# A change to a kernel

A Trainium2 kernel in raw Bass. Each change is traced through the code before it is run; then its result is given, and at the end why.

## The inputs

From the reference program:

~~~python
D_MODEL = 1024
BATCH = 1
SEQ = 512
DEPTH = 1
MEM_TOKENS = 256
EPS = 1e-6
MLA_HEADS = 8
MLA_NOPE = 64
MLA_ROPE = 32
MLA_V = 64
MLA_Q_RANK = 256
MLA_KV_RANK = 128
ROPE_BASE = 10000.0
Q_BLOCK = 128
HY_WIDTH = D_MODEL - MLA_HEADS * MLA_V
HY_ORDER = 2
HY_DIRS = 2
HY_BANDS = 16
HY_EMB = 1 + 2 * HY_BANDS
HY_FFN = 64
HY_TARGET = 1e-2
HY_FAST_PCT = 0.3
HY_SLOW_PCT = 1.5
OFF_Q = 0
OFF_KV = OFF_Q + MLA_Q_RANK
OFF_KR = OFF_KV + MLA_KV_RANK
OFF_HY = OFF_KR + MLA_ROPE
IN_COLS = OFF_HY + 3 * HY_WIDTH
MEM_HEADS = 4
MEM_HEAD_DIM = D_MODEL // MEM_HEADS
N_GROUPS = 4
EXPERTS_PER_GROUP = 8
TOP_K_IN_GROUP = 2
D_EXPERT = 256
DEPTH_2 = 2
GRID_W = 64
CTX_LEN = 256
N_MIXERS = 2
NORM_EPS = 1e-6
N_HEADS = 16
N_KV_HEADS = 4
HEAD_DIM = D_MODEL // N_HEADS
KV_GROUP = N_HEADS // N_KV_HEADS
ROPE_THETA = 10000.0
ROPE_PAIRS = HEAD_DIM // 4
RWKV_HEAD = 64
RWKV_HEADS = D_MODEL // RWKV_HEAD
DECAY_LORA = 64
ICLR_LORA = 64
GATE_LORA = 128
GN_EPS = 64e-5
def setup_inputs(seed=0):
    out = dict(first_inputs(seed))
    for name, value in second_inputs(seed + 1).items():
        if name != "x":
            out[name + "_2"] = value
    return out
def setup_inputs(seed=0):
    import zlib
    import numpy as np
    out = dict(_drawn_inputs(seed))
    spreads = {}
    factors = {'rwkv_k_k_2': 4.469, 'rwkv_ln_g_2': 4.489, 'rwkv_ln_b_2': 4.151}
    for name, (base, spread) in spreads.items():
        noise = np.random.default_rng([zlib.crc32(name.encode()), seed]).standard_normal(out[name].shape)
        drawn = base * np.exp(spread * noise) if base else spread * noise
        out[name] = __import__('jax').numpy.asarray(drawn.astype(out[name].dtype))
    for name, factor in factors.items():
        out[name] = (out[name] * factor).astype(out[name].dtype)
    return out
~~~

## The kernel

This version passes the check below. Parts that the changes do not touch are left out, as marked.

~~~python
from contextlib import ExitStack
import numpy as np
import concourse.bass as bass
from concourse import mybir
from concourse.alu_op_type import AluOpType as ALU
F32R = mybir.dt.float32r
F32 = mybir.dt.float32
U32 = mybir.dt.uint32
ACT = mybir.ActivationFunctionType
AX = mybir.AxisListType.X
P = 128
D = 1024
KC = D // P
T = 512
C = 256
TC = T + C
EPS = 1e-6
BANK = 512
SLAB = 2048
# ... lines 20 to 27 left out
QH, KVH, HD = 16, 4, 64
# ... lines 29 to 33 left out
    at, out = 0, {}
# ... lines 35 to 45 left out
    at, out = 0, {}
# ... lines 47 to 56 left out
TCOL, NTAB = table_columns()
# ... lines 58 to 121 left out
OVER = 8
PAIRS = [pair for j in range(OVER) for pair in ((False, 2 * j), (False, 2 * j + 1), (True, j))]
# ... lines 124 to 127 left out
    at = {}
# ... lines 129 to 155 left out
SLABS, RING_SLABS, NSLAB = slab_layout()
def pack_slabs(a):
    wall = np.zeros((NSLAB, P, SLAB), np.float32)
# ... lines 159 to 224 left out
    def put(name, x, at=0):
# ... lines 226 to 230 left out
    for name, src in [("mix_g", "mix_norm_g"), ("qn_g", "q_norm_g"), ("kvn_g", "kv_norm_g"), ("aout_g", "attn_out_g"),
                      ("hyout_g", "hy_out_g"), ("cross_g", "cross_norm_g"), ("mem_g", "mem_norm_g"),
                      ("ffn_g", "ffn_norm_g"), ("conv_b", "hy_conv_b"), ("hb1", "hy_b1"), ("hb2", "hy_b2"),
                      ("k_k", "rwkv_k_k_2"), ("k_a", "rwkv_k_a_2"),
                      ("ln_g", "rwkv_ln_g_2"), ("ln_b", "rwkv_ln_b_2")]:
# ... lines 236 to 263 left out
        self.m, self.eng, self.name = m, eng, name
        self.step, self.steps = m.sem(f"{name}_step"), 0
# ... lines 266 to 268 left out
    def next_step(self):
        self.steps += 1
        return self.steps
    def nth(self, what, n=1):
        self.counts[what] = self.counts.get(what, 0) + n
        return self.counts[what]
    def next_bank(self, n=1):
        if n == 2 and self.bank_at % 8 == 7:
            self.bank_at += 1
        b = self.bank_at % 8
        self.bank_at += n
        self.bank_full, self.bank_free = self.m.bank_full[b], self.m.bank_free[b]
        self.bank_free2 = self.m.bank_free[(b + 1) % 8]
        self.bank_frees = [(self.m.bank_free[b + i], self.freed[b + i]) for i in range(n) if self.freed[b + i]]
        self.filled[b] += 1
        for i in range(n):
            self.freed[b + i] += 1
        self.fill = self.filled[b]
        self.read_out = self.m.bank_free[b], self.freed[b]
        return self.m.psum[:, b * BANK:(b + n) * BANK]
# ... lines 289 to 297 left out
class Mem:
    def __init__(self, nc, ctx):
        self.nc, self.ctx, self.sems = nc, ctx, {}
    def sem(self, name):
        if name not in self.sems:
            self.sems[name] = self.ctx.enter_context(self.nc.semaphore(name))
        return self.sems[name]
    def sb(self, name, shape):
        return self.ctx.enter_context(self.nc.sbuf_tensor(name, shape, F32))
# ... lines 307 to 309 left out
    def at(self, off, *shape, parts=P):
        n = int(np.prod(shape))
        assert off + n <= ARENA, (off, shape)
        v = self.arena[0:parts, off:off + n]
        if len(shape) == 2:
            v = v.rearrange("p (a b) -> p a b", a=shape[0])
        if len(shape) == 3:
            v = v.rearrange("p (a b c) -> p a b c", a=shape[0], b=shape[1])
        return v
# ... lines 319 to 322 left out
    def vec(self, name, i=0, n=1, parts=P):
        c = VCOL[name][0] + i
        return self.vecs[0:parts, c:c + n]
    def tab(self, name, i=0, n=None, parts=P):
        c, w = TCOL[name]
        return self.tabs[0:parts, c + i:c + i + (w if n is None else n)]
ARENA = 34624
HIGH = ARENA - SLOTS * SLAB - 832
NX, NC_ = (0, T), (T, C)
def matmuls(L, out, pairs):
    for i, (a, b) in enumerate(pairs):
        last = L.eng.matmul(out, a, b, start=(i == 0), stop=(i == len(pairs) - 1))
    return last
def split_matmuls(L, m, out, terms, ready=None):
    for i, (a_hi, a_lo, b_hi, b_lo) in enumerate(terms):
        if ready is not None:
            L.eng.wait_ge(m.sem(ready), L.nth(ready))
        L.eng.matmul(out, a_hi, b_hi, start=(i == 0), stop=False)
        L.eng.matmul(out, a_hi, b_lo, start=False, stop=False)
        last = L.eng.matmul(out, a_lo, b_hi, start=False, stop=(i == len(terms) - 1))
    return last
# ... lines 344 to 370 stand in the diff
    for c in range(n):
        L.eng.activation(sq(c), src(c), ACT.Square).then_inc(m.sem("squares"), 1)
        L.eng.wait_ge(m.sem("squares"), L.nth("squares"))
    w = sq(0).shape[1]
    ps = L.next_bank()
    L.eng.wait_ge(L.bank_full, L.fill)
    if root_used:
        L.eng.wait_ge(m.sem("root_used"), L.nth("root_used"))
    L.eng.activation(m.root[:, :w], ps[:, :w], ACT.Sqrt, bias=m.tab(eps), scale=1.0 / (n * P)).then_inc(L.step, 1)
    L.eng.wait_ge(L.step, L.next_step())
# ... lines 381 to 387 stand in the diff
    L.eng.reciprocal(m.root[:, :w], m.root[:, :w]).then_inc(L.step, 1)
    L.eng.wait_ge(L.step, L.next_step())
# ... lines 390 to 398 stand in the diff
def ready_matmuls(L, m, out, pairs, what="chunk_ready"):
    for i, (a, b) in enumerate(pairs):
        L.eng.wait_ge(m.sem(what), L.nth(what))
        last = L.eng.matmul(out, a, b, start=(i == 0), stop=(i == len(pairs) - 1))
    return last
def project_tensor(L, m, name, rhs, groups, kc=KC, cols=256, n=None, ready=0):
    for i in range(len(SLABS[name]) if n is None else n):
        w = L.next_slab(name, i)
        L.eng.wait_ge(L.landed, L.landings)
        for t in range(cols // P):
            for lo, wd in groups:
# ... lines 410 to 413 left out
                if i == t == 0 and ready > 0:
                    ready -= 1
                    ready_matmuls(L, m, ps[:, :wd], pairs).then_inc(L.bank_full, 1)
                else:
                    matmuls(L, ps[:, :wd], pairs).then_inc(L.bank_full, 1)
        L.eng.drain().then_inc(m.sem("slab_used"), 1)
        for first, last in guests(name, i):
# ... lines 421 to 441 left out
def pair_attention_tensor(L, m, A):
    steps = pair_steps(A)
    n, turned = len(steps), {}
    for i in range(n + 2):
        if i < n:
# ... lines 447 to 451 left out
            for lo, w in A.spans:
                for half, (ps, full) in enumerate(banks):
                    last = matmuls(L, ps[:, lo:lo + w], A.score(*steps[i], half, lo, w))
                    if lo + w == A.keys:
                        last.then_inc(full, 1)
# ... lines 457 to 558 left out
    def __init__(self, m, pairs, qts, keys, at, score, value, out, side_by_side=True):
# ... lines 560 to 710 left out
        self.sums = m.at(26136, 4, HW)
# ... lines 712 to 740 left out
def chunk(t, lo=0, n=None):
    return lambda c: t[:, c, lo:(t.shape[2] if n is None else lo + n)]
def gains(m, name, at=0):
# ... lines 744 to 751 left out
    ps = L.next_bank()
    for bank_free, count in L.bank_frees:
        L.eng.wait_ge(bank_free, count)
    matmuls(L, ps, [(w[:, k * P:(k + 1) * P], h(k)) for k in range(KC)]).then_inc(L.bank_full, 1)
    ps = L.next_bank()
    for bank_free, count in L.bank_frees:
# ... lines 758 to 764 left out
    ps = L.next_bank()
    for bank_free, count in L.bank_frees:
# ... lines 767 to 791 left out
        ps = L.next_bank()
# ... lines 793 to 800 left out
    ps = L.next_bank()
# ... lines 802 to 812 left out
        ps = L.next_bank()
# ... lines 814 to 845 left out
        ps = L.next_bank()
# ... lines 847 to 874 left out
        ps = L.next_bank()
        for bank_free, count in L.bank_frees:
# ... lines 877 to 879 left out
        ps = L.next_bank()
        for bank_free, count in L.bank_frees:
# ... lines 882 to 886 left out
    L.eng.wait_ge(m.sem("root_used"), L.nth("root_used"))
# ... lines 888 to 892 left out
        ps = L.next_bank()
# ... lines 894 to 900 left out
        ps = L.next_bank()
# ... lines 902 to 909 left out
    L.eng.sem_inc(m.sem("root_used"), 1)
# ... lines 911 to 915 left out
        ps = L.next_bank()
# ... lines 917 to 920 left out
        ps = L.next_bank()
# ... lines 922 to 943 left out
        ps = L.next_bank()
        for bank_free, count in L.bank_frees:
# ... lines 946 to 951 left out
def turn_scalar(L, m, dst):
    for d in range(4):
        ps = L.next_bank()
        L.eng.wait_ge(L.bank_full, L.fill)
        out, src = dst(d, ps)
# ... lines 957 to 961 left out
    ps = L.next_bank()
    for bank_free, count in L.bank_frees:
# ... lines 964 to 966 left out
    ps = L.next_bank()
# ... lines 968 to 1027 left out
        for part, even, odd in ((even_part, tabs.even_c, tabs.odd_c), (odd_part, tabs.even_s, tabs.odd_s)):
# ... lines 1029 to 1035 left out
        for part in range(2):
# ... lines 1037 to 1045 left out
        for part in range(2):
# ... lines 1047 to 1062 left out
def inverse0_tensor(L, m, B):
    banks = []
    for g in range(2):
        L.eng.wait_ge(m.sem("products"), L.nth("products"))
        sr, dr, si, di = [B.y[:, 4 * g + i, :] for i in range(4)]
        for t in range(4):
# ... lines 1069 to 1073 left out
            ps, full = banks[t]
# ... lines 1075 to 1079 left out
def inverse1_tensor(L, m, B):
    L.even_bank()
    banks = []
    for g in range(2):
        L.eng.wait_ge(m.sem("products"), L.nth("products"))
        sr, dr, si, di = [B.y[:, 4 * g + i, :] for i in range(4)]
        for c in range(4):
# ... lines 1087 to 1091 left out
            ps, full = banks[c]
# ... lines 1093 to 1129 left out
        ps = L.next_bank()
# ... lines 1131 to 1135 left out
    for part in range(2):
        L.next_bank()
        copied, even = L.read_out, B.even[:, 2 * g + part, :]
        ps = L.next_bank()
# ... lines 1140 to 1173 left out
def product_vector(L, m, B, order):
    first = halves_vector(L, m, B, 0)
# ... lines 1176 to 1194 left out
        ps = L.next_bank()
# ... lines 1196 to 1209 left out
        ps = L.next_bank(2)
# ... lines 1211 to 1237 left out
def add_to_x(L, m, col=None, lo=0, w=T):
# ... lines 1239 to 1257 left out
        for first, last in guests("mv", i):
# ... lines 1259 to 1263 left out
    norm_scalar(L, m, chunk(m.x), chunk(B.h), KC, root_used=True)
    for i in range(4):
        read_banks(L, 2, odd, lambda g, ps: L.eng.activation(B.mk[:, 2 * i + g, :], ps[:, :C], ACT.Copy))
        for first, last in guests("mk", i):
# ... lines 1268 to 1270 left out
        for first, last in guests("mv", i):
# ... lines 1272 to 1275 left out
    L.eng.sem_inc(m.sem("root_used"), 1)
# ... lines 1277 to 1280 left out
        for first, last in guests("mk", i):
# ... lines 1282 to 1284 left out
        for first, last in guests("mv", i):
# ... lines 1286 to 1292 left out
    ps = L.next_bank()
    for bank_free, count in L.bank_frees:
        L.eng.wait_ge(bank_free, count)
    for t in range(4):
        last = matmuls(L, ps[:, t * 36:(t + 1) * 36], [(B.h[:, k, t * P:(t + 1) * P], w[:, k * 36:(k + 1) * 36])
                                                       for k in range(KC)])
# ... lines 1299 to 1312 left out
    ps = L.next_bank()
    for bank_free, count in L.bank_frees:
# ... lines 1315 to 1347 left out
def route_vector(L, m, B):
# ... lines 1349 to 1351 left out
    ps = L.next_bank()
# ... lines 1353 to 1402 left out
    for i, src in enumerate((p1, x)):
        e.tensor_reduce(B.weights[:, i, :], src.rearrange("p (a b) -> p a b", a=4), AX, ALU.add).then_inc(L.step, 1)
# ... lines 1405 to 1408 left out
    ps = L.next_bank()
# ... lines 1410 to 1419 left out
    e.tensor_tensor_scan(ends, m.tab("ones", 0, 32), over, 0.0, ALU.mult, ALU.add).then_inc(L.step, 1)
    L.eng.wait_ge(L.step, L.next_step())
    e.tensor_tensor(base, ends, over, ALU.subtract).then_inc(L.step, 1)
# ... lines 1423 to 1451 left out
    at = row[:, 32:80].rearrange("p (a b) -> p a b", a=16)
# ... lines 1453 to 1460 left out
    at = 6 * (i % 2) + PART.index((which, part))
# ... lines 1462 to 1464 left out
    at = P * (n + (16 if over else 0))
    return slice(at, at + P)
def moe_weights_sync(sp, m, B, wall, i, parts):
    over, n = PAIRS[i]
    for which, part in parts:
        slab, at = pair_slab(B, i, which, part)
        if i >= 2:
            if part < 2:
                sp.wait_ge(m.sem("pair_hidden"), i - 1)
# ... lines 1474 to 1480 stand in the diff
    moe_weights_sync(sp, m, B, wall, 1, PART)
    for i in range(2, NPAIR):
        if not PAIRS[i][0]:
            moe_weights_sync(sp, m, B, wall, i, PART)
def moe_pool(L, m, B, wall):
# ... lines 1486 to 1496 left out
    most = P * (SLABS["moe"][-1] + 1) - 1
    for i in range(-2, NPAIR):
        late = i + 2 < NPAIR and PAIRS[i + 2][0]
        if late:
            v = PAIRS[i + 2][1]
            L.eng.wait_ge(m.sem("pair_hidden"), i + 1)
            for which, part in PART[:4]:
# ... lines 1504 to 1510 stand in the diff
            L.eng.dma_start(m.moe_out[pair_rows(i), :], B.y_out[i % 2]).then_inc(m.sem(f"pair_stored{i % 2}"), 16)
        if late:
            for which, part in PART[4:]:
# ... lines 1514 to 1520 stand in the diff
        for w in range(2):
# ... lines 1522 to 1529 stand in the diff
        ps = L.next_bank()
        for bank_free, count in L.bank_frees:
            L.eng.wait_ge(bank_free, count)
        for c in range(4):
            at = (4 * half + c) * P
            last = L.eng.transpose(ps[:, c * P:(c + 1) * P], B.hg[i % 2][:, at:at + P], m.tab("ident"))
        last.then_inc(L.bank_full, 1)
def pair_first_tensor(L, m, B, i):
    L.eng.wait_ge(m.sem("pair_turned_low"), i + 1)
    L.eng.wait_ge(m.sem("pair_turned_high"), i + 1)
    ps = L.next_bank()
    for bank_free, count in L.bank_frees:
        L.eng.wait_ge(bank_free, count)
    for k in range(KC):
        for which in range(2):
            slab, at = pair_slab(B, i, which, k // 4)
# ... lines 1546 to 1553 left out
    ps = L.next_bank()
    for bank_free, count in L.bank_frees:
        L.eng.wait_ge(bank_free, count)
    for k in range(2):
        last = L.eng.transpose(ps[:, k * P:(k + 1) * P], B.hidden[i % 2][:, k * P:(k + 1) * P], m.tab("ident"))
    last.then_inc(L.bank_full, 1)
def pair_down_tensor(L, m, B, i):
    L.eng.wait_ge(m.sem("hidden_turned"), i + 1)
    for half in range(2):
        ps = L.next_bank()
        for bank_free, count in L.bank_frees:
            L.eng.wait_ge(bank_free, count)
        for k in range(2):
            for which in range(2):
                slab, at = pair_slab(B, i, which, 2)
# ... lines 1569 to 1603 left out
    ps = L.next_bank()
# ... lines 1605 to 1610 left out
def moe_scalar(L, m, B):
# ... lines 1612 to 1616 left out
    for i in range(NPAIR + 1):
# ... lines 1618 to 1636 left out
        if i < NPAIR:
            ps = L.next_bank()
            L.eng.wait_ge(L.bank_full, L.fill)
            L.eng.activation(B.hidden_t[i % 2], ps[:, 0:256].rearrange("p (a b) -> p a b", b=P), ACT.Copy).then_inc(m.sem("hidden_turned"), 1)
# ... lines 1641 to 1646 left out
    ps = L.next_bank()
# ... lines 1648 to 1692 left out
BOTH = [NX, NC_]
XCH, ALLCH = T // CH, TC // CH
MASK = {"before": (0, 1), "upto": (2, 3)}
class Block2:
    def __init__(self, m):
# ... lines 1698 to 1701 left out
        self.att, self.catt = [PairAttention(
# ... lines 1703 to 1705 left out
            lambda a, half, kt, part, at=at: self.v[:, at // P + kt, a // 2 * HD:(a // 2 + 1) * HD],
# ... lines 1707 to 1709 left out
        self.sq = m.at(16896, 2, TC)
        self.root2 = m.at(18432, 2, TC)
        self.rot = m.at(19968, T)
        self.gate = m.at(6144, 2, TC)
        self.hidden = m.at(7680, 4, TC).rearrange("p (a b) c -> p a b c", a=2)
        self.hidden_low = m.rounded("ffn_hidden_low", 7680, 2, 2, TC)
# ... lines 1716 to 1722 stand in the diff
        self.pr = m.at(18432, KC, T)
        self.tw = m.at(30720, TC)
        self.ta = m.at(31488, TC)
# ... lines 1726 to 1728 left out
        at = [4096]
# ... lines 1730 to 1742 left out
        at[0] = 32768
# ... lines 1744 to 1754 left out
    ps = L.next_bank()
    for bank_free, count in L.bank_frees:
# ... lines 1757 to 1767 left out
        ps = L.next_bank()
        for bank_free, count in L.bank_frees:
# ... lines 1770 to 1774 left out
def mod_scalar(L, m, first, last):
    ps = L.next_bank()
    L.eng.wait_ge(L.bank_full, L.fill)
    L.eng.activation(mod_row(m, L.mods), ps[:, :256], ACT.Copy).then_inc(L.step, 1)
# ... lines 1779 to 1785 left out
def mod_vector(L, m, first, last):
    L.next_bank()
    L.mods += 1
    for n in range(L.mods - 1 - (not first), L.mods - (not last)):
        ps = L.next_bank()
        L.eng.wait_ge(L.bank_full, L.fill)
        i, s = divmod(n, 24)
        L.eng.tensor_tensor(m.mods[i][:, 4 * s:4 * s + 4].rearrange("p (a b) -> p a b", b=2),
                            ps[:, :4].rearrange("p (a b) -> p a b", b=2),
                            bcast(m.vec("mod_b", 48 * i + 2 * s, 2), 2), ALU.add).then_inc(L.step, 1)
        L.eng.wait_ge(L.step, L.next_step())
        L.eng.sem_inc(L.bank_free, 1)
def mod_gains_vector(L, m, i, n):
    mod = m.mods[i].rearrange("p (a b) -> p a b", b=2)
    src = mod[:, 8 * (3 * n + 1):8 * (3 * n + 2), :]
    dst = m.modg[:, 16 * n:16 * n + 16].rearrange("p (a b) -> p a b", b=2)
    L.eng.tensor_scalar(dst, src, 1.0, None, ALU.add).then_inc(L.step, 1)
    L.eng.wait_ge(L.step, L.next_step())
    L.eng.tensor_tensor(dst, dst, bcast(m.vec(("n1_g", "n2_g")[n], 8 * i, 8), 2), ALU.mult).then_inc(L.step, 1)
# ... lines 1805 to 1827 stand in the diff
def qkv_tensor(L, m, B):
    for c in range(CHUNKS + 2):
        if c < CHUNKS:
# ... lines 1831 to 1833 left out
            for lo, wd in BOTH:
# ... lines 1835 to 1838 left out
                if c == 0:
                    ready_matmuls(L, m, ps[:, :wd], pairs).then_inc(L.bank_full, 1)
                else:
                    matmuls(L, ps[:, :wd], pairs).then_inc(L.bank_full, 1)
# ... lines 1843 to 1854 left out
        if 1 <= c <= CHUNKS:
            L.eng.wait_ge(m.sem("squares"), L.nth("squares"))
# ... lines 1857 to 1862 left out
        if c >= 2:
# ... lines 1864 to 1867 left out
            L.eng.matmul(ps, m.tab("swap16"), head_chunk(B, c - 2)[:, 0:T], start=True, stop=True).then_inc(L.bank_full, 1)
def qkv_scalar(L, m, B):
    for c in range(CHUNKS + 2):
        if c < CHUNKS:
# ... lines 1872 to 1874 left out
            L.eng.activation(head_chunk(B, c)[:, T:TC], ps[:, :C], ACT.Copy).then_inc(L.step, 1)
# ... lines 1876 to 1879 left out
        if 1 <= c <= CHUNKS:
            i = c - 1
            L.eng.wait_ge(m.sem("projected"), L.nth("projected"))
            L.eng.activation(B.sq[:, i % 2, :], head_chunk(B, i), ACT.Square).then_inc(m.sem("squares"), 1)
            L.eng.wait_ge(m.sem("squares"), L.nth("squares"))
            ps = L.next_bank(2)
            L.eng.wait_ge(L.bank_full, L.fill)
            if i >= 2:
                L.eng.wait_ge(m.sem("root_used"), L.nth("root_used"))
            L.eng.activation(B.root2[:, i % 2, :], ps[:, :TC], ACT.Sqrt, bias=m.tab("eps"), scale=1.0 / HD).then_inc(L.step, 1)
# ... lines 1890 to 1892 left out
            L.eng.sem_inc(m.sem("root"), 1)
# ... lines 1894 to 1896 left out
    L.eng.wait_ge(m.sem("root_used"), L.nth("root_used", 2))
def qkv_vector(L, m, B):
    L.eng.tensor_scalar(m.vec("q_gain"), m.vec("q_gain"), HD ** -0.5, None, ALU.mult).then_inc(L.step, 1)
    L.eng.wait_ge(L.step, L.next_step())
    L.eng.wait_ge(m.sem("rope_ax"), L.nth("rope_ax", 16))
    for c in range(CHUNKS + 2):
# ... lines 1903 to 1911 left out
        if 1 <= c <= CHUNKS:
            x = head_chunk(B, c - 1)
            L.next_bank(2)
            L.eng.wait_ge(m.sem("root"), L.nth("root"))
            r = B.root2[:, (c - 1) % 2, :]
            L.eng.reciprocal(r, r).then_inc(L.step, 1)
            L.eng.wait_ge(L.step, L.next_step())
            L.eng.scalar_tensor_tensor(x, x, m.vec("q_gain" if c - 1 < KC else "k_gain"), r, ALU.mult, ALU.mult).then_inc(m.sem("root_used"), 1)
            L.eng.wait_ge(m.sem("root_used"), L.nth("root_used"))
# ... lines 1921 to 1933 left out
def gated_add(L, m, i, part):
    def add(c, g, ps):
        w = BOTH[g][1]
# ... lines 1937 to 1962 stand in the diff
        for bank_free, count in L.bank_frees:
            L.eng.wait_ge(bank_free, count)
        pairs = [(w[:, at + k * P:at + (k + 1) * P], B.lp[:, k, lo:lo + wd]) for k in range(KC)]
        if i == 0:
            ready_matmuls(L, m, ps[:, :wd], pairs).then_inc(L.bank_full, 1)
        else:
            matmuls(L, ps[:, :wd], pairs).then_inc(L.bank_full, 1)
# ... lines 1970 to 1978 left out
def squares_tensor(L, hh, pairs, n=TT):
    ps = L.next_bank()
    for bank_free, count in L.bank_frees:
# ... lines 1982 to 1987 left out
def feats_tensor(L, p, pairs, n=TT):
    ps = L.next_bank()
    for bank_free, count in L.bank_frees:
# ... lines 1991 to 1997 left out
    lo, hi = tiles
    ps = L.next_bank()
    for bank_free, count in L.bank_frees:
        L.eng.wait_ge(bank_free, count)
    for t in range(lo, hi):
        last = L.eng.transpose(ps[:, (t - lo) * P:(t - lo + 1) * P], src[:, t * P:(t + 1) * P], m.tab("ident"))
# ... lines 2004 to 2010 left out
    ps = L.next_bank()
    for bank_free, count in L.bank_frees:
# ... lines 2013 to 2020 left out
    ps = L.next_bank()
    for bank_free, count in L.bank_frees:
# ... lines 2023 to 2059 left out
        last = L.eng.matmul(ps[:, 2 * t:2 * t + 2], src[:, t * P:(t + 1) * P], m.tab("heads64")[:, 0:P:CH], start=True, stop=True)
# ... lines 2061 to 2063 left out
        last = L.eng.matmul(ps[:, t * P:(t + 1) * P], src[:, t * P:(t + 1) * P], m.tab("ident"), start=True, stop=True)
# ... lines 2065 to 2067 left out
    ps = L.next_bank()
    for bank_free, count in L.bank_frees:
# ... lines 2070 to 2072 left out
    ps = L.next_bank()
# ... lines 2074 to 2076 left out
def removal_inverse_vector(L, m, B, u):
    L.next_bank()
    root = m.stat[:, 0:ALLCH]
# ... lines 2080 to 2090 left out
    ps = L.next_bank(2)
    for bank_free, count in L.bank_frees:
# ... lines 2093 to 2376 left out
def unit_vector(L, m, B, u, before, done, after):
# ... lines 2378 to 2392 left out
    first, upto = MASK["before"][d], MASK["upto"][d]
# ... lines 2394 to 2492 left out
def readout_root_scalar(L, m, B):
    ps = L.next_bank()
    L.eng.wait_ge(L.bank_full, L.fill)
    L.eng.activation(m.stat[:, ALLCH:ALLCH + XCH], ps[:, 0:XCH], ACT.Sqrt, bias=m.tab("gn_eps"),
                     scale=1.0 / 64).then_inc(L.bank_free, 1)
    L.next_bank()
def readout_inverse_vector(L, m, B):
    L.next_bank()
    root = m.stat[:, ALLCH:ALLCH + XCH]
# ... lines 2502 to 2524 left out
def readout_scale_vector(L, m, B, u, bonus):
    e = L.eng
    b = B.ua[:, 0:T]
    ps, full, fill, free, with_bonus = bonus
# ... lines 2529 to 2534 left out
def readout_vector(L, m, B, u, terms):
# ... lines 2536 to 2543 left out
    L.eng.wait_ge(*L.read_out)
# ... lines 2545 to 2597 left out
def build(nc, a):
    with ExitStack() as ctx:
# ... lines 2600 to 2611 left out
        m.modg = m.sb("modg", [P, 32])
        m.one_less_ka = m.sb("one_less_ka", [P, 8])
        m.tot, m.mid = [m.sb(n, [P, ALLCH])[:, :] for n in ("chunk_total", "chunk_middle")]
        m.ecol = [m.sb(f"chunk_carry{d}", [P, ALLCH])[:, :] for d in range(2)]
        m.modg, m.root, m.one_less_ka = [t[:, :] for t in (m.modg, m.root, m.one_less_ka)]
        m.arena_place = -(-nc.sbuf_base // 32) * 32
# ... lines 2618 to 2625 stand in the diff
        m.high = m.rounded("slab_high", HIGH, SLOTS, SLAB)
        m.filters = [nc.dram_tensor(f"filters{i}", (P, 8 * HW), F32).ap() for i in range(2)]
        m.moe_rows = nc.dram_tensor("moe_rows", (P * NPAIR, D), F32).ap()
        m.moe_out = nc.dram_tensor("moe_out", (P * NPAIR, D), F32).ap()
        B, R = Block1(m), Block2(m)
        wall = a["wall"]
        block = ctx.enter_context(nc.Block())
        @block.sync
        def _(sp):
            sp.dma_start(m.x[:, 0:KC // 2, :], a["x"][:, 0:KC // 2, :]).then_inc(m.sem("x_landed"), 16)
            for n in range(RING_SLABS):
                if n == SLABS["mq"][0]:
                    sp.wait_ge(m.sem("rows_zeroed"), 32)
                    sp.wait_ge(m.sem("room_for_mem"), 1)
                    moe_weights_sync(sp, m, B, wall, 0, PART[:5])
                if n >= SLOTS:
                    sp.wait_ge(m.sem("slab_used"), n - SLOTS + 1)
                sp.dma_start(m.ring[:, n % SLOTS, :], wall[n]).then_inc(m.slab_landed[n % SLOTS], 16)
# ... lines 2644 to 2646 left out
        def _(pool):
            L = Lane(m, pool, "pool")
            load = lambda dst, src, what: pool.dma_start(dst, src).then_inc(m.sem(what), 16)
            tab = lambda name, n: a["tabs"][:, TCOL[name][0]:TCOL[name][0] + n]
# ... lines 2651 to 2670 left out
            L.eng.wait_ge(m.sem("room_for_mem"), L.nth("room_for_mem"))
            load(B.mem, a["mem"], "mem_landed")
# ... lines 2673 to 2681 stand in the diff
            pool.dma_start(spill[:, :, TC:2 * TC], R.pv).then_inc(m.sem("spilled"), 16)
            L.eng.wait_ge(m.sem("r_ready"), L.nth("r_ready"))
            pool.dma_start(spill[:, :, 2 * TC:2 * TC + T], R.pr).then_inc(m.sem("spilled"), 16)
            pool.wait_ge(m.sem("spilled"), 48)
            load(R.masks, tab("masks", 1024), "wkv_tables")
            load(R.eye, tab("eye", 64), "wkv_tables")
# ... lines 2688 to 2695 left out
        def _(pe):
# ... lines 2697 to 2737 left out
            for i in range(2):
# ... lines 2739 to 2741 left out
                if i == 0:
# ... lines 2743 to 2748 left out
                        pe.wait_ge(m.sem("scalar_stage_done"), L.nth("scalar_stage_done"))
                    project_tensor(L, m, "wo0", chunk(R.o), BOTH)
# ... lines 2751 to 2758 stand in the diff
                        pe.wait_ge(m.sem("scalar_stage_done"), L.nth("scalar_stage_done"))
                    w = L.next_slab("lora1")
                    L.eng.wait_ge(L.landed, L.landings)
                    for part in range(2):
                        lora_tensor(L, m, R, w, part * D, BOTH)
# ... lines 2764 to 2797 left out
        def _(act):
# ... lines 2799 to 2814 left out
            act.activation(m.cond[:, :, 0:2], m.vec("cond", 0, 16).rearrange("p (a b) -> p a b", b=2), ACT.Silu).then_inc(m.sem("cond"), 1)
# ... lines 2816 to 2842 left out
            norm_scalar(L, m, chunk(m.x), chunk(B.h), KC)
# ... lines 2844 to 2850 stand in the diff
                    qkv_scalar(L, m, R)
                    act.sem_inc(m.sem("scalar_stage_done"), 1)
# ... lines 2853 to 2857 left out
                    for s in range(4):
                        read_banks(L, 4, never, None)
                        for first, last in guests("wo0", s):
                            mod_scalar(L, m, first, last)
# ... lines 2862 to 2884 stand in the diff
                    act.wait_ge(m.sem("vector_stage_done"), L.nth("vector_stage_done"))
                    recurrence_scalar(L, m, R)
                    act.sem_inc(m.sem("scalar_stage_done"), 1)
                    act.wait_ge(m.sem("vector_stage_done"), L.nth("vector_stage_done"))
                    read_banks(L, 8, never, None)
# ... lines 2890 to 2896 stand in the diff
                act.sem_inc(m.sem("scalar_stage_done"), 1)
                act.wait_ge(m.sem("vector_stage_done"), L.nth("vector_stage_done"))
            norm_scalar(L, m, chunk(m.x), chunk(R.h, 0, T), KC)
# ... lines 2900 to 2902 left out
        def _(dve):
# ... lines 2904 to 2955 left out
            for i in range(2):
# ... lines 2957 to 2960 left out
                if i == 0:
# ... lines 2962 to 2971 left out
                    for s in range(4):
                        read_banks(L, 4, always, lambda g, ps: add2(2 * s + g // 2, g % 2, ps))
                        for first, last in guests("wo0", s):
                            mod_vector(L, m, first, last)
# ... lines 2976 to 2986 stand in the diff
                                mod_vector(L, m, first, last)
                        dve.sem_inc(m.sem("vector_stage_done"), 1)
                        dve.wait_ge(m.sem("scalar_stage_done"), L.nth("scalar_stage_done"))
                        if which == 3:
# ... lines 2991 to 3030 left out
~~~

## The check

Each version is built for the chip and then run in the instruction-level simulator with its race detector on. The run must end, and the outputs must be finite and agree with the reference within bounds. A version can fail by a data race, a semaphore race, a deadlock, NaN or inf, wrong values, a read of memory that it has not written, or a refusal by the build. The simulator fills memory that was never written with NaN and refuses most reads of bytes that still belong to an earlier tile.

## Change 1, to the kernel above

~~~diff
--- before.py
+++ after.py
@@ -344,27 +344,23 @@
 def round_slab(L, m, n):
     L.eng.wait_ge(m.slab_landed[n % SLOTS], 16 * (n // SLOTS + 1))
     L.eng.activation(m.high[:, n % SLOTS, :], m.ring[:, n % SLOTS, :], ACT.Copy).then_inc(m.sem("slab_rounded"), 1)
-def split_slabs(L, m, name):
-    for n in sorted(SLABS[name + "_gate"] + SLABS[name + "_up"] + SLABS[name + "_down"]):
+def split_slabs(L, m, name, first=0, last=None):
+    for n in sorted(SLABS[name + "_gate"] + SLABS[name + "_up"] + SLABS[name + "_down"])[first:last]:
         L.eng.wait_ge(m.sem("slab_rounded"), L.nth("slab_rounded"))
         L.eng.tensor_tensor(m.low[:, n % SLOTS, :], m.ring[:, n % SLOTS, :], m.high[:, n % SLOTS, :].bitcast(F32),
                             ALU.subtract).then_inc(m.sem("slab_split"), 1)
-def split_h_vector(L, m, S, lo, wd):
-    h = slice(lo, lo + wd)
-    for c in range(KC):
-        split_vector(L, m, S.h[:, c, h], S.h_high[:, c, h], S.h_low[:, c, h], "h_split")
 def split_vector(L, m, x, high, low, what):
     L.eng.tensor_copy(high, x).then_inc(L.step, 1)
     L.eng.wait_ge(L.step, L.next_step())
     L.eng.tensor_tensor(low, x, high.bitcast(F32), ALU.subtract).then_inc(m.sem(what), 1)
     L.nth(what)
-def norm_tensor(L, m, sq, n, lo=0):
+def norm_tensor(L, m, sq, n, what="squares"):
     ps = L.next_bank()
     for bank_free, count in L.bank_frees:
         L.eng.wait_ge(bank_free, count)
     w = sq(0).shape[1]
     for c in range(n):
-        L.eng.wait_ge(m.sem("squares"), L.nth("squares"))
+        L.eng.wait_ge(m.sem(what), L.nth(what))
         last = L.eng.matmul(ps[:, :w], m.tab("ones"), sq(c), start=(c == 0), stop=(c == n - 1))
     last.then_inc(L.bank_full, 1)
 def norm_scalar(L, m, src, sq, n, eps="eps", root_used=False):
@@ -381,7 +377,7 @@
     L.eng.sem_inc(L.bank_free, 1)
     L.eng.sem_inc(m.sem("root"), 1)
     L.nth("root")
-def norm_vector(L, m, src, dst, n, gain, bias=None, each=False):
+def norm_vector(L, m, src, dst, n, gain, each=False):
     L.next_bank()
     w = src(0).shape[1]
     L.eng.wait_ge(m.sem("root"), L.nth("root"))
@@ -390,9 +386,6 @@
     for c in range(n):
         L.eng.scalar_tensor_tensor(dst(c), src(c), gain(c), m.root[:, :w], ALU.mult, ALU.mult).then_inc(L.step, 1)
         L.eng.wait_ge(L.step, L.next_step())
-        if bias:
-            L.eng.tensor_scalar(dst(c), dst(c), bias(c), None, ALU.add).then_inc(L.step, 1)
-            L.eng.wait_ge(L.step, L.next_step())
         if each:
             L.eng.sem_inc(m.sem("chunk_ready"), 1)
             L.nth("chunk_ready")
@@ -1474,7 +1467,7 @@
             else:
                 sp.wait_ge(m.sem("pair_out_low"), i - 1)
                 sp.wait_ge(m.sem("pair_out_high"), i - 1)
-        sp.dma_start(slab, wall[SLABS["moe"][3 * (2 * n + which) + part]]).then_inc(m.pair_landed[at], 16)
+        sp.dma_start(slab, wall[SLABS["moe"][3 * (2 * n + which) + part]]).then_inc(m.pair_landed[at // 2], 16)
 def moe_sync(sp, m, B, wall):
     sp.wait_ge(m.sem("room_for_moe"), 1)
     moe_weights_sync(sp, m, B, wall, 0, PART[5:])
@@ -1504,7 +1497,7 @@
                 slab, at = pair_slab(B, i + 2, which, part)
                 col = 3 * (2 * v + which) + part
                 L.eng.indirect_dma_start(slab, None, slabs, bass.IndirectOffsetOnAxis(ap=slab_rows[:, col:col + 1], axis=0),
-                                         bounds_check=most, oob_is_err=False).then_inc(m.over_landed[at], 16)
+                                         bounds_check=most, oob_is_err=False).then_inc(m.over_landed[at // 2], 16)
         if i >= 0:
             L.eng.wait_ge(m.sem("pair_out_low"), i + 1)
             L.eng.wait_ge(m.sem("pair_out_high"), i + 1)
@@ -1514,7 +1507,7 @@
                 slab, at = pair_slab(B, i + 2, which, part)
                 col = 3 * (2 * v + which) + part
                 L.eng.indirect_dma_start(slab, None, slabs, bass.IndirectOffsetOnAxis(ap=slab_rows[:, col:col + 1], axis=0),
-                                         bounds_check=most, oob_is_err=False).then_inc(m.over_landed[at], 16)
+                                         bounds_check=most, oob_is_err=False).then_inc(m.over_landed[at // 2], 16)
     for half in range(2):
         L.eng.wait_ge(m.sem(f"pair_stored{half}"), 16 * (NPAIR // 2))
     for a in range(4):
@@ -1522,8 +1515,8 @@
             L.eng.indirect_dma_start(B.y_in[a][w], None, m.moe_out,
                                      bass.IndirectOffsetOnAxis(ap=rows[:, 4 * w + a:4 * w + a + 1], axis=0)).then_inc(m.sem(f"rows_back{a}"), 16)
 def pair_wait(L, m, i, at):
-    landing = 16 * len([q for q in range(i % 2, i + 1, 2) if PAIRS[q][0] == PAIRS[i][0]])
-    L.eng.wait_ge((m.over_landed if PAIRS[i][0] else m.pair_landed)[at], landing)
+    landing = 32 * len([q for q in range(i % 2, i + 1, 2) if PAIRS[q][0] == PAIRS[i][0]])
+    L.eng.wait_ge((m.over_landed if PAIRS[i][0] else m.pair_landed)[at // 2], landing)
 def pair_turn_tensor(L, m, B, i):
     L.eng.wait_ge(m.sem(f"pair_rows{i % 2}"), 16 * (i // 2 + 1))
     for half in range(2):
@@ -1716,7 +1709,9 @@
         self.hidden_high = m.rounded("ffn_hidden_high", 10752, 2, 2, TC)
         self.h_low = m.rounded("h_low", 0, KC, TC)
         self.h_high = m.rounded("h_high", 13824, KC, TC)
-        self.xx = m.at(6144, KC, TC)
+        self.root_c = m.at(20480, C)
+        self.sums = m.at(6144, KC, TC)
+        self.half_share, self.kept_share = m.at(33000, 48), m.at(33048, 48)
         self.lp = m.at(12288, KC, TC)
         self.pk = m.at(18432, KC, TC)
         self.pv = m.at(24576, KC, TC)
@@ -1805,23 +1800,103 @@
     L.eng.wait_ge(L.step, L.next_step())
 def mod_col(m, i, part, w):
     return lambda c: m.mods[i][:, 2 * (8 * part + c) + w:2 * (8 * part + c) + w + 1]
+def mod_gain(m, n, w):
+    return lambda c: m.modg[:, 16 * n + 2 * c + w:16 * n + 2 * c + w + 1]
 def modnorm_tensor(L, m, B, ctx=True):
     norm_tensor(L, m, chunk(B.h, 0, T), KC)
     if ctx:
-        norm_tensor(L, m, chunk(B.h, T, C), KC)
-def modnorm_scalar(L, m, B, ctx=True):
+        norm_tensor(L, m, chunk(B.h, T, C), KC, "ctx_squares")
+def modnorm_pool(L, m, B):
+    h, xc = chunk(B.h, T, C), chunk(m.xc)
+    L.eng.wait_ge(m.sem("residual"), L.nth("residual"))
+    for c in range(KC):
+        L.eng.tensor_tensor(h(c), xc(c), xc(c), ALU.mult).then_inc(m.sem("ctx_squares"), 1)
+    L.eng.wait_ge(m.sem("ctx_root"), L.nth("ctx_root"))
+    for c in range(KC):
+        L.eng.tensor_tensor(h(c), xc(c), B.root_c, ALU.mult).then_inc(m.sem("ctx_scaled"), 1)
+def affine_scalar(L, m, B, i, n, c, w):
+    what = ("chunk_scaled", "ctx_scaled")[w]
+    L.eng.wait_ge(m.sem(what), L.nth(what))
+    h = chunk(B.h, *BOTH[w])(c)
+    return L.eng.activation(h, h, ACT.Identity, bias=mod_col(m, i, 3 * n, w)(c), scale=mod_gain(m, n, w)(c))
+def modnorm_scalar(L, m, B, i, n, ctx=True):
     norm_scalar(L, m, chunk(m.x), chunk(B.h, 0, T), KC)
     if ctx:
-        norm_scalar(L, m, chunk(m.xc), chunk(B.h, T, C), KC, root_used=True)
+        ps = L.next_bank()
+        L.eng.wait_ge(L.bank_full, L.fill)
+        L.eng.activation(B.root_c, ps[:, :C], ACT.Sqrt, bias=m.tab("eps"), scale=1.0 / D).then_inc(L.bank_free, 1)
+    if n == 1:
+        split_h_scalar(L, m, B, i, ctx)
+    elif i == 0:
+        for w in range(2):
+            for c in range(KC):
+                affine_scalar(L, m, B, i, n, c, w).then_inc(m.sem("chunk_ready"), 1)
+    else:
+        L.eng.wait_ge(m.sem("shares"), L.nth("shares"))
+        for c in range(KC + 1):
+            if c < KC:
+                affine_scalar(L, m, B, i, n, c, 0)
+                affine_scalar(L, m, B, i, n, c, 1).then_inc(m.sem("h_ready"), 1)
+            if c > 0:
+                L.eng.wait_ge(m.sem("h_ready"), L.nth("h_ready"))
+                kept_scalar(L, m, B, FIRST_LERP, c - 1)
+def split_h_scalar(L, m, B, i, ctx):
+    for w in range(1 + ctx):
+        h = slice(BOTH[w][0], BOTH[w][0] + BOTH[w][1])
+        for c in range(KC + 1):
+            if c < KC:
+                affine_scalar(L, m, B, i, 1, c, w).then_inc(m.sem("h_ready"), 1)
+            if c > 0:
+                L.eng.wait_ge(m.sem("h_ready"), L.nth("h_ready"))
+                L.eng.activation(B.h_high[:, c - 1, h], B.h[:, c - 1, h], ACT.Copy).then_inc(m.sem("h_rounded"), 1)
+def split_h_vector(L, m, B, c, w):
+    h = slice(BOTH[w][0], BOTH[w][0] + BOTH[w][1])
+    L.eng.wait_ge(m.sem("h_rounded"), L.nth("h_rounded"))
+    L.eng.tensor_tensor(B.h_low[:, c, h], B.h[:, c, h], B.h_high[:, c, h].bitcast(F32), ALU.subtract).then_inc(m.sem("h_split"), 1)
+    L.nth("h_split")
+def ctx_root_vector(L, m, B, full):
+    L.eng.wait_ge(*full)
+    L.eng.reciprocal(B.root_c, B.root_c).then_inc(m.sem("ctx_root"), 1)
+    L.eng.wait_ge(m.sem("ctx_root"), L.nth("ctx_root"))
 def modnorm_vector(L, m, B, i, n, ctx=True):
-    for w, x in enumerate((m.x, m.xc)[:1 + ctx]):
-        norm_vector(L, m, chunk(x), chunk(B.h, *BOTH[w]), KC,
-                    lambda c: m.modg[:, 16 * n + 2 * c + w:16 * n + 2 * c + w + 1], mod_col(m, i, 3 * n, w), each=(i == n == 0))
-        if w == 0 and ctx:
-            L.eng.sem_inc(m.sem("root_used"), 1)
-            L.nth("root_used")
-        if n == 1:
-            split_h_vector(L, m, B, *BOTH[w])
+    if ctx:
+        L.eng.sem_inc(m.sem("residual"), 1)
+    if i == 1 and n == 0:
+        shares_vector(L, m, B)
+    L.next_bank()
+    L.eng.wait_ge(m.sem("root"), L.nth("root"))
+    L.eng.reciprocal(m.root, m.root).then_inc(L.step, 1)
+    L.eng.wait_ge(L.step, L.next_step())
+    if ctx:
+        L.next_bank()
+        full = L.read_out
+        if i == 1:
+            ctx_root_vector(L, m, B, full)
+    for c in range(KC):
+        L.eng.tensor_tensor(B.h[:, c, 0:T], m.x[:, c, :], m.root, ALU.mult).then_inc(m.sem("chunk_scaled"), 1)
+        L.nth("chunk_scaled")
+        if n == 1 and c >= 2:
+            split_h_vector(L, m, B, c - 2, 0)
+    if ctx and i == 0:
+        ctx_root_vector(L, m, B, full)
+    if n == 1:
+        for c in range(KC - 2, KC):
+            split_h_vector(L, m, B, c, 0)
+        if ctx:
+            for c in range(KC):
+                split_h_vector(L, m, B, c, 1)
+        L.eng.wait_ge(m.sem("h_split"), L.nth("h_split", 0))
+    if i == 1 and n == 0:
+        for c in range(KC):
+            if c % 2 == 0:
+                L.eng.wait_ge(m.sem("h_ready"), L.nth("h_ready"))
+                shift_chunk(L, m, B, c).then_inc(L.step, 1)
+                L.eng.wait_ge(L.step, L.next_step())
+            else:
+                L.nth("h_ready")
+                L.eng.wait_ge(m.sem("shift_summed"), L.nth("shift_summed"))
+            lerp_chunk_vector(L, m, B, FIRST_LERP, c)
+        L.eng.wait_ge(m.sem("chunk_ready"), L.nth("chunk_ready", 0))
 CHUNKS = KC + 4
 def head_chunk(B, c):
     return B.q[:, c, :] if c < KC else B.k[:, c - KC, :]
@@ -1937,26 +2012,39 @@
         o = (m.x, m.xc)[g][:, c, :]
         return L.eng.scalar_tensor_tensor(o, ps[:, :w], mod_col(m, i, part, g)(c), o, ALU.mult, ALU.add)
     return add
-def shift_vector(L, m, B):
+FIRST_LERP = 2
+def shares_vector(L, m, B):
     e = L.eng
-    for lo, w in BOTH:
-        h, x = B.h[:, :, lo:lo + w], B.xx[:, :, lo:lo + w]
-        e.tensor_tensor(x[:, :, 1:w - 1], h[:, :, 0:w - 2], h[:, :, 2:w], ALU.add).then_inc(L.step, 1)
-        L.eng.wait_ge(L.step, L.next_step())
-        e.tensor_copy(x[:, :, 0:1], h[:, :, 1:2]).then_inc(L.step, 1)
-        L.eng.wait_ge(L.step, L.next_step())
-        e.tensor_copy(x[:, :, w - 1:w], h[:, :, w - 2:w - 1]).then_inc(L.step, 1)
-        L.eng.wait_ge(L.step, L.next_step())
+    lerp = m.vec("lerp", 0, 48)
+    e.tensor_scalar(B.half_share, lerp, 0.5, None, ALU.mult)
+    e.tensor_scalar(B.kept_share, lerp, -1.0, 1.0, ALU.mult, ALU.add)
+    e.tensor_scalar(m.one_less_ka, m.vec("k_a", 0, 8), -1.0, 1.0, ALU.mult, ALU.add).then_inc(m.sem("shares"), 1)
+    L.eng.wait_ge(m.sem("shares"), L.nth("shares"))
+def shift_chunk(L, m, B, c):
+    h, x = B.h[:, c, :], B.sums[:, c, :]
+    L.eng.tensor_tensor(x[:, 1:TC - 1], h[:, 0:TC - 2], h[:, 2:TC], ALU.add).then_inc(L.step, 1)
+    L.eng.wait_ge(L.step, L.next_step())
+    L.eng.tensor_copy(x[:, 0:T + 1:T], h[:, 1:T + 2:T])
+    return L.eng.tensor_copy(x[:, T - 1:TC:C], h[:, T - 2:TC - 1:C])
+def shift_pool(L, m, B):
+    for c in range(1, KC, 2):
+        L.eng.wait_ge(m.sem("h_ready"), L.nth("h_ready", 2))
+        shift_chunk(L, m, B, c).then_inc(m.sem("shift_summed"), 1)
+def kept_scalar(L, m, B, j, c):
+    L.eng.activation(B.lp[:, c, :], B.h[:, c, :], ACT.Identity, scale=B.kept_share[:, 8 * j + c:8 * j + c + 1]).then_inc(m.sem("kept"), 1)
+    L.nth("kept")
+def lerp_scalar(L, m, B, j):
     for c in range(KC):
-        e.scalar_tensor_tensor(B.xx[:, c, :], B.xx[:, c, :], 0.5, B.h[:, c, :], ALU.mult, ALU.subtract).then_inc(L.step, 1)
-        L.eng.wait_ge(L.step, L.next_step())
-    e.tensor_scalar(m.one_less_ka, m.vec("k_a", 0, 8), -1.0, 1.0, ALU.mult, ALU.add).then_inc(L.step, 1)
-    L.eng.wait_ge(L.step, L.next_step())
+        kept_scalar(L, m, B, j, c)
+def lerp_chunk_vector(L, m, B, j, c):
+    L.eng.wait_ge(m.sem("kept"), L.nth("kept"))
+    L.eng.scalar_tensor_tensor(B.lp[:, c, :], B.sums[:, c, :], B.half_share[:, 8 * j + c:8 * j + c + 1], B.lp[:, c, :],
+                               ALU.mult, ALU.add).then_inc(m.sem("chunk_ready"), 1)
+    L.nth("chunk_ready")
 def lerp_vector(L, m, B, j):
     for c in range(KC):
-        L.eng.scalar_tensor_tensor(B.lp[:, c, :], B.xx[:, c, :], m.vec("lerp", 8 * j + c), B.h[:, c, :],
-                                        ALU.mult, ALU.add).then_inc(m.sem("chunk_ready"), 1)
-        L.eng.wait_ge(m.sem("chunk_ready"), L.nth("chunk_ready"))
+        lerp_chunk_vector(L, m, B, j, c)
+    L.eng.wait_ge(m.sem("chunk_ready"), L.nth("chunk_ready", 0))
 def lora_tensor(L, m, B, w, at, groups):
     for i, (lo, wd) in enumerate(groups):
         ps = L.next_bank()
@@ -2618,8 +2706,8 @@
         m.arena = m.sb("arena", [P, ARENA])
         m.psum = ctx.enter_context(nc.psum_tensor("psum", [P, 8 * BANK], F32))
         m.bank_full = [m.sem(f"bank_full{b}") for b in range(8)]
-        m.pair_landed = [m.sem(f"pair_slab_landed{s}") for s in range(12)]
-        m.over_landed = [m.sem(f"over_slab_landed{s}") for s in range(12)]
+        m.pair_landed = [m.sem(f"pair_slabs_landed{s}") for s in range(6)]
+        m.over_landed = [m.sem(f"over_slabs_landed{s}") for s in range(6)]
         m.bank_free = [m.sem(f"bank_free{b}") for b in range(8)]
         m.slab_landed = [m.sem(f"slab_landed{s}") for s in range(SLOTS)]
         m.mod_rows = [m.at(at, 2, 256) for at in (23552, 34112)]
@@ -2673,9 +2761,14 @@
             L.eng.wait_ge(m.sem("room_for_moe"), L.nth("room_for_moe"))
             load(B.tabs, tab("upper", 211), "route_tabs")
             moe_pool(L, m, B, wall)
+            modnorm_pool(L, m, R)
             L.eng.wait_ge(m.sem("room_for_rope"), L.nth("room_for_rope"))
             load(R.rope, tab("cos_ax", 1024).rearrange("p (a b) -> p a b", a=2), "rope_ax")
-            split_slabs(L, m, "ffn0")
+            split_slabs(L, m, "ffn0", 0, 2)
+            modnorm_pool(L, m, R)
+            split_slabs(L, m, "ffn0", 2)
+            modnorm_pool(L, m, R)
+            shift_pool(L, m, R)
             spill = a["spill"]
             L.eng.wait_ge(m.sem("kv_ready"), L.nth("kv_ready"))
             pool.dma_start(spill[:, :, 0:TC], R.pk).then_inc(m.sem("spilled"), 16)
@@ -2751,8 +2844,6 @@
                     pe.wait_ge(m.sem("vector_stage_done"), L.nth("vector_stage_done"))
                     pe.wait_ge(m.sem("scalar_stage_done"), L.nth("scalar_stage_done"))
                 else:
-                    pe.wait_ge(m.sem("vector_stage_done"), L.nth("vector_stage_done"))
-                    pe.wait_ge(m.sem("scalar_stage_done"), L.nth("scalar_stage_done"))
                     for name in ("rw_k", "rw_v"):
                         project_tensor(L, m, name, chunk(R.lp), BOTH, ready=1)
                         pe.wait_ge(m.sem("vector_stage_done"), L.nth("vector_stage_done"))
@@ -2844,7 +2935,7 @@
             act.sem_inc(m.sem("scalar_stage_done"), 1)
             act.wait_ge(m.sem("vector_stage_done"), L.nth("vector_stage_done"))
             for i in range(2):
-                modnorm_scalar(L, m, R)
+                modnorm_scalar(L, m, R, i, 0)
                 act.sem_inc(m.sem("scalar_stage_done"), 1)
                 act.wait_ge(m.sem("vector_stage_done"), L.nth("vector_stage_done"))
                 if i == 0:
@@ -2862,23 +2953,26 @@
                     act.sem_inc(m.sem("scalar_stage_done"), 1)
                     act.wait_ge(m.sem("vector_stage_done"), L.nth("vector_stage_done"))
                 else:
-                    act.sem_inc(m.sem("scalar_stage_done"), 1)
-                    act.wait_ge(m.sem("vector_stage_done"), L.nth("vector_stage_done"))
-                    for dst, name in ((R.pk, "rw_k"), (R.pv, "rw_v")):
+                    for dst, name, which in ((R.pk, "rw_k", 2), (R.pv, "rw_v", 3)):
+                        if which != FIRST_LERP:
+                            lerp_scalar(L, m, R, which)
                         for s in range(4):
                             read_banks(L, 4, always, copy(lambda g: chunk(dst, *BOTH[g % 2])(2 * s + g // 2)))
                             for first, last in guests(name, s):
                                 mod_scalar(L, m, first, last)
                         act.sem_inc(m.sem("scalar_stage_done"), 1)
                         act.wait_ge(m.sem("vector_stage_done"), L.nth("vector_stage_done"))
-                    for dst, f in ((R.tw, ACT.Tanh), (R.ta, ACT.Copy)):
+                    for dst, f, which in ((R.tw, ACT.Tanh, 1), (R.ta, ACT.Copy, 4)):
+                        lerp_scalar(L, m, R, which)
                         read_banks(L, 2, always, lambda g, ps: act.activation(
                             dst[:, BOTH[g][0]:BOTH[g][0] + BOTH[g][1]], ps[:, :BOTH[g][1]], f))
                         act.sem_inc(m.sem("scalar_stage_done"), 1)
                         act.wait_ge(m.sem("vector_stage_done"), L.nth("vector_stage_done"))
+                    lerp_scalar(L, m, R, 5)
                     read_banks(L, 1, always, lambda g, ps: act.activation(R.tg, ps, ACT.Sigmoid))
                     act.sem_inc(m.sem("scalar_stage_done"), 1)
                     act.wait_ge(m.sem("vector_stage_done"), L.nth("vector_stage_done"))
+                    lerp_scalar(L, m, R, 0)
                     act.wait_ge(m.sem("spilled"), 32)
                     read_banks(L, 8, always, copy(lambda g: R.pr[:, g, :]))
                     act.sem_inc(m.sem("scalar_stage_done"), 1)
@@ -2890,7 +2984,7 @@
                     act.sem_inc(m.sem("scalar_stage_done"), 1)
                     act.wait_ge(m.sem("vector_stage_done"), L.nth("vector_stage_done"))
                 swiglu_first_scalar(L, m, f"ffn{i}")
-                modnorm_scalar(L, m, R, i == 0)
+                modnorm_scalar(L, m, R, i, 1, i == 0)
                 act.sem_inc(m.sem("scalar_stage_done"), 1)
                 act.wait_ge(m.sem("vector_stage_done"), L.nth("vector_stage_done"))
                 swiglu_scalar(L, m, f"ffn{i}", FF // 256, R.gate, BOTH[:2 - i])
@@ -2976,11 +3070,9 @@
                     dve.sem_inc(m.sem("vector_stage_done"), 1)
                     dve.wait_ge(m.sem("scalar_stage_done"), L.nth("scalar_stage_done"))
                 else:
-                    shift_vector(L, m, R)
-                    dve.sem_inc(m.sem("vector_stage_done"), 1)
-                    dve.wait_ge(m.sem("scalar_stage_done"), L.nth("scalar_stage_done"))
                     for which, banks, name in ((2, 16, "rw_k"), (3, 16, "rw_v"), (1, 2, ""), (4, 2, ""), (5, 1, ""), (0, 8, "")):
-                        lerp_vector(L, m, R, which)
+                        if which != FIRST_LERP:
+                            lerp_vector(L, m, R, which)
                         for s in range(4 if name else 1):
                             read_banks(L, banks // 4 if name else banks, never, None)
                             for first, last in guests(name, s):
~~~

### Trace

1. The diff, hunk by hunk.
- `split_slabs` takes a slice. The old `split_h_vector` goes, and `norm_tensor` takes a semaphore name.
- `norm_vector` loses its bias step.
- Pair slabs: `pair_landed` and `over_landed` go from 12 to 6 semaphores, indexed `at // 2`, and the wait becomes 32 per landing.
- Block2: `root_c` at 20480..20736, `sums` at 6144..12288, `half_share` at 33000..33048, `kept_share` at 33048..33096.
- Modnorm: squares and scaling of the ctx half go to Pool, the affine part to Scalar, the root to Vector. Semaphores: `residual`, `ctx_squares`, `ctx_root`, `ctx_scaled`, `chunk_scaled`, `h_ready`, `h_rounded`, `shares`.
- Shift and lerp: `shift_chunk` runs on Vector (even c) and Pool (odd c); Scalar writes `lp` (`kept`) and Vector finishes it.
- Drivers: Pool gains three `modnorm_pool` calls and `shift_pool`. One stage handshake around `shift_vector` leaves PE, Scalar and Vector.

2. Pair semaphores. The slot is `at = 6 * (i % 2) + PART.index(...)`, so i=0 uses semaphores 0, 1, 2 and i=1 uses 3, 4, 5. The slices `PART[:4]` and `PART[4:]` split at index 4, so a shared semaphore never mixes the two release conditions. At i=0 both DMAs give 32, and `landing` is 32*1. Could slab i+2 fill the count for i? Its DMA waits `pair_hidden` (part < 2) or both `pair_out` semaphores for pair i, which come after PE waited for the full 32. Two DMAs sharing one semaphore are harmless when only their full sum is awaited: the Trainium skill's DMA page says partial values say nothing and only the full increment means landed. Pair 0's last slab comes later from `moe_sync`, and only the down phase needs it.

3. Ctx statistics. Vector's `sem_inc(residual)` happens for (i,n) = (0,0), (0,1), (1,0); Pool waits 1, 2, 3. Pool writes `h(c)` = xc², 8 incs; PE waits 8 in `norm_tensor(..., "ctx_squares")`, then incs the bank. Scalar writes `root_c` and incs `bank_free`. Vector waits `full = L.read_out`, takes the reciprocal and incs `ctx_root`. Pool then overwrites `h(c)`. PE's reads are done by then, since `bank_full` follows its last matmul. Pool's operands are all SBUF, so they are legal. Scalar's next write of `root_c` comes after its 8 waits on `ctx_scaled`, so Pool's reads are over.

4. Does `root_c` overlap the rope table or Pool's other tiles? Rope's place and the increment of `room_for_rope` are in left-out lines; this stays undecided.

5. `chunk_scaled`: Vector incs 8 per modnorm, four modnorms. Scalar waits `nth` once per w=0 chunk, so the counts match: 8, 16, 24, 32.

6. FFN split at (0,1). Scalar's `affine_scalar(...).then_inc(m.sem("h_ready"), 1)` runs for w=0 and w=1, c=0..7: 16 increments of `h_ready`. Scalar's own `L.nth("h_ready")` counts to 16. `h_rounded` also gets 16; Vector waits 8 in the w=0 part and 8 more in w=1. Vector's side of this modnorm never calls `L.nth("h_ready")`, and neither does Pool's `modnorm_pool`.

7. Shift edges. `x[:, 0:T+1:T]` gives columns 0 and 512 from h columns 1 and 513. `x[:, T-1:TC:C]` gives 511 and 767 from 510 and 766. These equal the old edge copies. The lerp is sums*0.5*l + h*(1-l), the old formula. The TensorTensor is waited before the copies overwrite its columns.

8. Modnorm (1,0), the `h_ready` waits. Scalar writes `h` chunk c in both halves and incs `h_ready` once per c, so the value goes from 16 to 17 at c=0 and to 24 at c=7. Scalar waits 17..24 by its own count. Does Vector wait the same values? Counts belong to a Lane: `self.counts[what] = self.counts.get(what, 0) + n`, and bookkeeping calls such as `L.nth("root")` after an increment fit one count per engine. Vector's first call is here, so c=0 waits `h_ready >= 1`, c=2 waits 3, c=6 waits 7. The semaphore already stands at 16 from step 6, so every wait passes at once.

9. Pool is the same: `L.nth("h_ready", 2)` gives 2, 4, 6, 8 for c=1, 3, 5, 7, against a value of at least 16. Pool reads `h[:, 1, :]` as soon as its ctx scaling has been issued.

10. Does something else order those reads? Vector's path before `shift_chunk(0)` is the root wait, the `ctx_root` wait and eight `chunk_scaled` writes; none follows Scalar's `activation(h, h, Identity)`. The `kept` wait sits in `lerp_chunk_vector`, after `shift_chunk`. For chunk 0, ctx half, the writers are Pool (scaling, `ctx_scaled`) and then Scalar (affine in place). Vector has no wait on `ctx_scaled` at all, so its read of `h[:, 0, 512:768]` is unordered even against Pool's scaling. For odd chunks Pool reads while Scalar may be rewriting them in place. The removed stage handshake, which stood after the shift, covered only later work.

11. `chunk_ready` has a related slip. At (0,0) Scalar now makes the 16 increments that Vector used to make and count, so Vector's count is 16 short at i=1. The closing wait `L.nth("chunk_ready", 0)` is then met early, and Vector can signal its stage before its last `lp` writes end. PE counts its own `chunk_ready` waits in full, so `rw_k` reads are less exposed.

12. `lp` for `FIRST_LERP`: Scalar waits its true `h_ready` count, then writes `lp`; `kept` is new and its counts match on both sides. Shares: Scalar waits `shares` 1, and Vector incs once with the third op. The last op's completion covers the two before it in a strict FIFO.

13. Deadlock check: the faulty waits are all too low, so none can block. PE's `ready=1` waits want 16 of `chunk_ready` per projection, but `lerp` gives 8. With `groups` BOTH at `i == t == 0`, `ready > 0` holds only for the first group, so 8 are consumed. This balances.

14. Weighing. The decisive fault is in steps 8 to 10: Vector and Pool read `B.h` in the second layer's shift behind waits that the first layer's FFN norm already met. It does not depend on the schedule for a detector that follows ordering. The step 11 slip comes a little later and is of the same kind. All increments of `h_ready` come from Scalar in order, so no two producers compete; the forecast is an unordered access to `B.h` rather than a semaphore race, with wrong values as the lesser possibility.

Verdict before the run: it fails with a data race (chance of passing: 5 in 100).

### Result

The version failed with a data race.

~~~text
RaceCondition: Single-core race (core 0)
READ(arena) without proper synchronization with prior op WRITE(arena) which is DVE instruction #1407, but this READ is only synchronized with DVE instructions through #1406.
Prior Instruction I-35871 : DVE TensorTensor wait:S[ctx_root]>=3 out=[dt.float32@arena_set:[[34624, 128], [1, 512]]] in=[dt.float32@x_residual_set:[[4096, 128], [1, 512]], dt.float32@root_set:[[512, 128], [1, 512]]] op=AluOpType.mult  update:S[chunk_scaled]++1
Current Instruction I-35880 : DVE TensorTensor wait:S[h_ready]>=1 out=[dt.float32@arena_set+6145:[[34624, 128], [1, 766]]] in=[dt.float32@arena_set:[[34624, 128], [1, 766]], dt.float32@arena_set+2:[[34624, 128], [1, 766]]] op=AluOpType.add  update:S[vector_step]++1
~~~

## Trying a fix

Steps 6 and 8 to 10 found it: #35880 is Vector's `shift_chunk(0)`, its `h_ready>=1` already met; #35871 is DVE #1407, the chunk 0 scaling. Vector and Pool must count the sixteen earlier increments. Step 11's `chunk_ready` lacks the same sixteen and is mended too.

~~~diff
--- before.py
+++ after.py
@@ -1851,4 +1851,5 @@
                 L.eng.activation(B.h_high[:, c - 1, h], B.h[:, c - 1, h], ACT.Copy).then_inc(m.sem("h_rounded"), 1)
 def split_h_vector(L, m, B, c, w):
+    L.nth("h_ready")
     h = slice(BOTH[w][0], BOTH[w][0] + BOTH[w][1])
     L.eng.wait_ge(m.sem("h_rounded"), L.nth("h_rounded"))
@@ -1860,4 +1861,6 @@
     L.eng.wait_ge(m.sem("ctx_root"), L.nth("ctx_root"))
 def modnorm_vector(L, m, B, i, n, ctx=True):
+    if i == n == 0:
+        L.nth("chunk_ready", 2 * KC)
     if ctx:
         L.eng.sem_inc(m.sem("residual"), 1)
@@ -2028,4 +2031,5 @@
     return L.eng.tensor_copy(x[:, T - 1:TC:C], h[:, T - 2:TC - 1:C])
 def shift_pool(L, m, B):
+    L.nth("h_ready", 2 * KC)
     for c in range(1, KC, 2):
         L.eng.wait_ge(m.sem("h_ready"), L.nth("h_ready", 2))
~~~

Vector now waits 17, 19, 21, 23 and Pool 18, 20, 22, 24, each reached when Scalar has finished both halves of that chunk, after `chunk_scaled` and `ctx_scaled`. Scalar's increments wait for neither reader, so no cycle arises. The closing `chunk_ready` wait regains 16; an uncounted increment in left-out lines could make it too high. Later lerps and tile overlaps, not yet reached, are the larger risk. Chance of passing: 80 in 100.

The patched version passed the check.

The run confirms that `B.h` is read in order once Vector and Pool count the earlier `h_ready` increments; the patched version was not run on a chip. It cures the fault and keeps the chunk-by-chunk hand-over that the change set out to make. The `chunk_ready` hunk was not tested alone, so it is not proven. In the forecast, "an uncounted increment in left-out lines could make it too high" is reversed: that makes the wait too low, and an excess count makes it too high.

## Why change 1 failed

A wait for a count orders a read only after the increments that bring the semaphore to that count; the message adds that a read needs synchronization with the prior write, on the same engine too. Before the change Vector wrote `B.h` itself and waited on `L.step` after each write.

A chip would likely be harmed (not run). Seven Vector writes follow the chunk 0 scaling, and the Trainium skill's VectorE page measured one intervening op as removing staleness. But the same stale wait leaves Scalar's in-place affine and Pool's ctx scaling unordered with the read, and engines synchronize only through semaphores.

The trace in hindsight. The forecast was right. Steps 6 and 8 decided it.

Step 10 stressed the Scalar and Pool writers. The message names Vector's own `chunk_scaled` write, behind the same stale wait.

Step 1 is false where it moves "the root to Vector": Scalar still takes the square root, and Vector takes only the reciprocal, as step 3 has it.

Step 13 is false where it says the "`ready=1` waits want 16 of `chunk_ready` per projection". Only the first group waits, so it is 8, as its own next lines find.

Step 11's short `chunk_ready` count on Vector rests partly on left-out lines. The patched version adds the 16 there, though no run showed that slip by itself.

Step 4 rested on left-out lines; the passing run reported no clash there, in the simulator only.

To carry over. When a change makes a semaphore serve a second phase, compare for each waiting lane its own count with all increments made earlier. A lane that did not count the first phase's increments waits for too low a value, which may already be reached.
